# A change to a kernel

A Trainium2 kernel in raw Bass. Each change is traced through the code before it is run; then its result is given, and at the end why.

## The inputs

From the reference program:

~~~python
D_MODEL = 1024
BATCH = 1
SEQ = 512
DEPTH = 2
N_MIXERS = 2
N_A_LAYERS = (DEPTH + 1) // 2
N_B_LAYERS = DEPTH // 2
GDN_HEADS = 8
GDN_DK = 128
GDN_DV = 128
GDN_CONV = 4
GDN_CHUNK = 64
GDN_HK = GDN_HEADS * GDN_DK
GDN_HV = GDN_HEADS * GDN_DV
GDN_IN = 2 * GDN_HK + 2 * GDN_HV + 2 * GDN_HEADS
GDN_CONV_CH = 2 * GDN_HK + GDN_HV
DSW_GROUPS = ((128, 1), (512, 4), (2048, 16))
DSW_N_GROUPS = len(DSW_GROUPS)
DSW_HEADS = 8
DSW_DH = 64
DSW_HG = DSW_HEADS * DSW_DH
DSW_IN = 3 * DSW_N_GROUPS * DSW_HG
REL_BUCKETS = 32
REL_MAX_DIST = 2048
REL_HEADS = DSW_N_GROUPS * DSW_HEADS
FFN_HIDDEN = -(-8 * D_MODEL // (3 * 256)) * 256
RMS_EPS = 1e-6
HEAD_DIM = 64
ROPE_THETA = 10000.0
NORM_EPS = 1e-6
NEG = -1e30
BRANCH_W = D_MODEL // 2
N_BRANCH = 4
NSA_HEADS = BRANCH_W // HEAD_DIM
NSA_KV = 2
NSA_R = NSA_HEADS // NSA_KV
CMP_LEN = 32
CMP_STRIDE = 16
CMP_HIDDEN = 256
SEL_LEN = 64
SEL_TOPK = 16
NSA_WINDOW = 512
SEL_Q_CHUNK = 32
FORCE_BONUS = 1e3
SWA_KV = 2
Q_BLOCK = 128
def setup_inputs(seed=0):
    out = dict(first_inputs(seed))
    for name, value in second_inputs(seed + 1).items():
        if name != "x":
            out[name + "_2"] = value
    return out
def setup_inputs(seed=0):
    import zlib
    import numpy as np
    out = dict(_drawn_inputs(seed))
    spreads = {}
    factors = {'norm_mix': 2.973,
     'gdn_out_norm': 4.472,
     'dsw_q_norm': 27.738,
     'dsw_k_norm': 21.986,
     'swa_sinks_2': 200.0,
     'conv_b_2': 200.0,
     'conv_ln_b_2': 200.0,
     'ffn_conv_b_2': 69.671,
     'norm_ffn': 6.61,
     'rel_bias': 3.225,
     'norm_mix_pre_2': 4.893,
     'norm_mix_post_2': 28.946,
     'norm_ffn_pre_2': 13.969,
     'norm_ffn_post_2': 28.574,
     'nsa_cmp_pos_2': 60.165,
     'conv_ln_g_2': 64.0,
     'pool_scale_2': 11.294,
     'nsa_cmp_w1_2': 2.726}
    for name, (base, spread) in spreads.items():
        noise = np.random.default_rng([zlib.crc32(name.encode()), seed]).standard_normal(out[name].shape)
        drawn = base * np.exp(spread * noise) if base else spread * noise
        out[name] = jnp.asarray(drawn.astype(out[name].dtype))
    for name, factor in factors.items():
        out[name] = (out[name] * factor).astype(out[name].dtype)
    return out
~~~

## The kernel

This version passes the check below. Parts that the changes do not touch are left out, as marked.

~~~python
import math
from contextlib import ExitStack, contextmanager
import numpy as np
import concourse.bass as bass
from concourse import mybir
from concourse.alu_op_type import AluOpType as ALU
F32 = mybir.dt.float32
ACT = mybir.ActivationFunctionType
LOG_AND_EXP, GELU, SILU = 6, 11, 18
NEG_TOP = -3.0e38
AX = mybir.AxisListType
ds = bass.ds
P = 128
S = 512
D = 1024
KT = D // P
TT = S // P
EPS = 1e-6
# ... lines 19 to 24 stand in the diff
LEVELS = 7
WG, WH, WD = 3, 8, 64
# ... lines 27 to 31 left out
FT = F1 // P
BW = 512
IN2 = 3608
CMP_LEN, CMP_STRIDE, CMP_HID = 32, 16, 256
# ... lines 36 to 39 left out
BANK = 58
# ... lines 41 to 46 left out
def constant_tables():
    p = np.arange(P)
    row, col = p[:, None], p[None, :]
# ... lines 50 to 61 left out
    hot = []
# ... lines 63 to 71 left out
    for dil in (4, 16):
        per, i = P // (dil // 4), p % (P // (dil // 4))
        order += [(((dil * i + b * dil // 4 + p // per) % P)[:, None] == col) * 1.0 for b in range(4)]
        of_tile.append(((dil * i) // P)[:, None] == np.arange(4)[None, :])
    t["order"] = np.concatenate(order + of_tile, 1) * 1.0
    inv = (1.0 / (np.float32(10000.0) ** (np.arange(0, 64, 2, dtype=np.float32) / np.float32(64)))).astype(np.float32)
# ... lines 78 to 83 stand in the diff
    seen = [end[None, :] <= (i * P + row) for i in range(TT)]
    t["cmpadd"] = np.concatenate([np.where(m, 0.0, NEG) for m in seen], 1)
    t["cmpmul"] = np.concatenate(seen, 1) * 1.0
    t["poolinv"] = np.broadcast_to(
        np.concatenate([1.0 / np.minimum(np.arange(16) + 1, w) for w in POOLW]), (P, 64))
    return {k: np.ascontiguousarray(v, dtype=np.float32) for k, v in t.items()}
# ... lines 90 to 106 left out
class Core:
    def __init__(self, nc, ctx, ins, out):
# ... lines 109 to 116 left out
        sb = lambda name, shape: ctx.enter_context(nc.sbuf_tensor(name, shape, F32))
        self.banks = [[ctx.enter_context(nc.semaphore(f"bank{b}_{i}")) for i in range(BANK)] for b in range(2)]
# ... lines 119 to 126 left out
        self.ident = sb("ident", [P, P])
        self.ones = sb("ones", [P, P])
# ... lines 129 to 133 left out
        self.ps = ctx.enter_context(nc.psum_tensor("psum", [P, 8, 512], F32))
# ... lines 135 to 137 left out
    def const(self, name, rows=P):
        w = TABLES[name].shape[1]
        return self.ins["constants"][0:rows, PLACES[name]:PLACES[name] + w]
# ... lines 141 to 143 left out
    def stage(self, **buffers):
        self.turn ^= 1
        bank, used = self.banks[self.turn], self.banks[1 - self.turn]
        numbers = [s.num for s in used]
        assert numbers == list(range(numbers[0], numbers[0] + BANK))
        with ExitStack() as ctx:
            made = [ctx.enter_context(self.nc.sbuf_tensor(f"{k}_{self.nc.next_id()}", list(v), F32))
                    for k, v in buffers.items()]
            block = ctx.enter_context(self.nc.Block(no_gpsimd_drain=True))
            @block.gpsimd
            def _(pool):
                pool.sem_clear(range(numbers[0], numbers[-1] + 1))
            yield (block, list(bank), *made)
def stream_weights(sp, c, steps, loads, loaded, done, first=0, ahead=0):
# ... lines 158 to 182 left out
def set_up(c, ring, w_ab, resets, scalars):
    nc, ins = c.nc, c.ins
    rows = []
# ... lines 186 to 198 left out
    for layer in range(DEPTH):
        pos = ins["nsa_cmp_pos_2"]
        vectors(f"cmp_pos{layer}", (pos[layer, 0, :, :], pos[layer, 1, :, :]))
    loads, at = [], 0
# ... lines 203 to 206 left out
        for part, c0, w in parts:
# ... lines 208 to 219 left out
    with c.stage(x_rows=[P, TT, D]) as (block, sems, x_rows):
# ... lines 221 to 224 left out
        row, cond_rows = x_rows[:, 0, 0:512], c.slots[0][0:KT, 2 * D:2 * D + P]
# ... lines 226 to 322 left out
    def __init__(self, c, sems, rows=5, columns=7):
        self.c, self.rows, self.columns = c, rows, columns
# ... lines 325 to 366 left out
    def __init__(self, c, sems, diagonal, gain, shift=None, bank=0):
        self.c, self.diagonal, self.gain, self.shift, self.bank = c, diagonal, gain, shift, bank
# ... lines 369 to 393 left out
class RowStats:
    LAST = KT - 2
    def __init__(self, c, sems, square, total, bank):
        self.c, self.square, self.total, self.bank = c, square, total, bank
# ... lines 398 to 409 left out
        for j, part in enumerate(self.parts(pe)):
# ... lines 411 to 420 left out
    def root(self, act):
# ... lines 422 to 425 left out
        c.nc.scalar.activation(of, of, ACT.Exp, scale=-0.5).then_inc(self.rooted, 1)
# ... lines 427 to 439 left out
        self.loaded, self.done, self.freed, self.before = loaded, done, freed, before
# ... lines 441 to 444 left out
    def sync(self, sp, ahead=0):
# ... lines 446 to 467 left out
def project_out(c, layer, w, kt, moving, finish):
    with c.stage(square=[P, 2, S], total=[P, S]) as (block, sems, square, total):
        out = ProjectOut(c, lambda n: columns(w, n * P, P), kt, moving, sems[0:2], sems[2], sems[3])
        stats = RowStats(c, sems[4:8], square, total, FFN_BANK)
# ... lines 472 to 508 left out
        self.c, self.hidden, self.sums_in, self.sums_hidden, self.work = c, hidden, sums_in, sums_hidden, work
        self.loaded = sems[0:2]
        self.before = 0
# ... lines 512 to 515 left out
        at = {"b11": 0, "b21": 0, "b22": 1, "t3": 1}
# ... lines 517 to 524 left out
    def sync(self, sp, load_in, load_out, ahead=False):
# ... lines 526 to 574 left out
        c, nc, at = self.c, self.c.nc, slice(q * self.HALF, (q + 1) * self.HALF)
# ... lines 576 to 620 left out
        def products(s, bank, hidden, k0, kc, begin, end, folds, first=False):
# ... lines 622 to 742 left out
class LayerAhead:
    HALVES = 2 * ADA_FIRST
    def __init__(self, c, ctx, layer, tile, scratch):
        sb = lambda name, shape: ctx.enter_context(c.nc.sbuf_tensor(name, shape, F32))
        self.c, self.layer, self.scratch = c, layer, scratch
# ... lines 748 to 750 left out
        self.rows = sb("bias_rows_here", [WH, 4, 256])
    def take(self, sems, room):
        self.hot = room.rearrange("p j k n -> p (j k n)")[0:BUCKETS + 1, 0:1024].rearrange("p (g n) -> p g n", g=4)
# ... lines 754 to 786 left out
    def scale_rows(self, dve, q, u, part):
# ... lines 788 to 791 left out
        for at in (2 * part, 2 * part + 1):
            k = 4 * u + at
            row, col = self.tile[:, u, at:at + 1, :], c.cond[:, k:k + 1]
# ... lines 795 to 812 left out
        at, b = 4 * ADA_TILES * self.layer, c.column("b_ada") + 4 * ADA_TILES * self.layer
# ... lines 814 to 817 left out
def swiglu(c, layer, ahead=None):
    nc = c.nc
    w_in, w_out = c.ins["w_ffn_in"][layer, :, :], c.ins["w_ffn_out"][layer, :, :]
    with c.nc.sbuf_tensor(f"ffn_hidden{layer}", [P, FT, S], F32) as hidden:
        with c.stage(gate=[P, 2, S], up=[P, 2, S], total=[P, S], square=[P, 2, S], sums_in=[P, 3, KT // 2, S // 2],
# ... lines 823 to 829 left out
            stats = RowStats(c, sems[16:20], square, total, NORM_BANK)
# ... lines 831 to 863 left out
            def _(act):
                def gates(i, first=0):
# ... lines 866 to 948 left out
    with c.stage(x_rows=[P, TT, D]) as (block, sems, x_rows):
# ... lines 950 to 969 left out
def gdn_rows(c, layer, decay_rows, decay_cols, ring, w_ab, resets, scalars):
    nc = c.nc
    G, E, B = range(3)
    with c.stage(stacked=[P, S], work=[GH, 4, S], root=[P, S]) as (block, sems, stacked, work, root):
# ... lines 974 to 977 left out
        N, REST = len(ring), ADA_ROWS
        row = ring[1][:, 0, :]
# ... lines 980 to 992 left out
        def _(pe):
# ... lines 994 to 1003 left out
            pe.wait_ge(rows_stacked, 4)
# ... lines 1005 to 1014 left out
        def _(act):
# ... lines 1016 to 1018 left out
            link.do(nc.scalar.activation(scalars[:, 2:3], scalars[:, 0:1], ACT.Exp))
            nc.scalar.activation(scalars[:, 3:4], scalars[:, 2:3], ACT.Copy, scale=-1.0).then_inc(rate_ready, 1)
            act.wait_ge(sum_ready, 1)
            link.do(nc.scalar.activation(work[:, 1, :], work[:, 0, :], ACT.Abs))
# ... lines 1023 to 1039 stand in the diff
            norm.vector(dve)
            dve.wait_ge(c.rows_loaded, 96)
            dve.wait_ge(projected, 1)
            nc.vector.tensor_scalar(work[:, 0, :], c.ps[0:GH, 0, :], scalars[:, 1:2], None, ALU.add).then_inc(sum_ready, 1)
            dve.wait_ge(log_ready, 1)
# ... lines 1045 to 1059 stand in the diff
            ada.keep(dve, REST, row)
            ada.add_bias(dve, ADA_FIRST, REST)
# ... lines 1062 to 1068 left out
class HeadProducts(SevenProducts):
# ... lines 1070 to 1074 left out
        self.work = c.x[:, 6:8, :].rearrange("p a s -> p (a s)").rearrange("p (j n) -> p j n", j=4)
# ... lines 1076 to 1082 left out
        nc, b, at = self.c.nc, lambda j: self.block(self.c.slots[pair], j), n * 8 + 4 * pair
# ... lines 1084 to 1098 left out
    def multiply(self, pe, n, pair, which, first=False):
        c, nc, at = self.c, self.c.nc, n * 8 + 4 * pair
# ... lines 1101 to 1130 left out
        nc, p, at, step = self.c.nc, self.product, n * 8 + 4 * pair, n * 2 + pair
# ... lines 1132 to 1142 left out
    def combine_late(self, dve, n, pair, c1, c2):
        nc, p, at, step = self.c.nc, self.product, n * 8 + 4 * pair, n * 2 + pair
        u2, u3, u4 = (self.work[:, j, :] for j in range(3))
        far = slice(self.HALF, S)
# ... lines 1147 to 1149 left out
        dve.wait_ge(self.link, at + 4)
        self.put(c1, far, u4, p(self.P3))
# ... lines 1152 to 1158 stand in the diff
        kb = root[:, 1, :]
        (consts, freed, filtered, convolved, silued, squared, summed, rooted, normed,
         picked, spread, kb_ready, exponent, decayed, products, k_turned, v_turned, q_decayed, dve_link,
# ... lines 1162 to 1165 left out
        raw = [st[name][:, GH - 1, :] for name in ("qk", "lt", "kd")]
        def z(n):
# ... lines 1168 to 1174 stand in the diff
        def _(pool):
            seven.gpsimd(pool)
        @block.tensor
        def _(pe):
            def head(n, s, follow):
# ... lines 1180 to 1187 left out
                for t in range(2):
                    last = nc.tensor.matmul(c.ps[:, 4 + t, :], c.ones[:, :], square[:, t, :], start=True, stop=True)
                last.then_inc(summed, 1)
                if follow:
# ... lines 1192 to 1201 stand in the diff
                    seven.multiply(pe, n + 1, 1, (P1, P2))
                pe.wait_ge(normed, n * 2 + 2)
                for t in range(TT):
                    last = nc.tensor.transpose(c.ps[:, 5, t * P:(t + 1) * P], qkv[:, 1, t * P:(t + 1) * P], c.ident[:, :])
# ... lines 1206 to 1230 left out
            keep_busy(c, pe, 3, 2)
# ... lines 1232 to 1238 stand in the diff
                act.wait_ge(seven.combined, n * 8 + (8 if t == 2 else 4))
                nc.scalar.activation(two_qkv[:, s, t, :], raw[t], ACT.Copy,
                                     scale=c.vec[:, ds(n + (cw + 3 * 24 + t * GH), 1)]).then_inc(filtered, 1)
            def silu(n, s, t):
                act.wait_ge(convolved, n * 3 + (t + 1))
                nc.scalar.activation(two_qkv[:, s, t, :], two_qkv[:, s, t, :], ACT.Silu).then_inc(silued, 1)
# ... lines 1245 to 1251 stand in the diff
                filter_tile(n, s, 2)
                nc.scalar.activation(z(n), z(n), ACT.Silu)
            def head(n, s, follow):
                qkv = two_qkv[:, s, :, :]
# ... lines 1256 to 1262 left out
                for t in range(2):
                    nc.scalar.activation(root[:, t, :], c.ps[:, 4 + t, :], ACT.Ln, bias=c.eps[:, :]).then_inc(rooted, 1)
                for t in range(2):
                    act.wait_ge(rooted, n * 2 + t + 1)
                    nc.scalar.activation(root[:, t, :], root[:, t, :], ACT.Exp, scale=-0.5).then_inc(inverted, 1)
                act.wait_ge(spread, n + 1)
                nc.scalar.activation(st["qd"][:, ds(n, 1), :], c.ps[:, 6, :].unsqueeze(1), ACT.Exp).then_inc(grown_ready, 1)
                act.wait_ge(grown_ready, n + 1)
                nc.scalar.activation(st["ends"][:, ds(n, 1), :], st["qd"][:, ds(n, 1), GC - 1:S:GC], ACT.Copy).then_inc(ends_ready, 1)
                act.wait_ge(exponent, n + 1)
                nc.scalar.activation(decay, decay, ACT.Exp).then_inc(decayed, 1)
# ... lines 1274 to 1281 left out
        @block.vector
# ... lines 1283 to 1289 stand in the diff
                link = Links(dve, taps_link, base + tiles[0] * (GCONV - 2) if tiles[0] else base)
                for t in tiles:
                    dve.wait_ge(filtered, n * 3 + t + 1)
                    for back in range(1, GCONV):
                        ins = nc.vector.scalar_tensor_tensor(
# ... lines 1295 to 1356 left out
def gdn_core(c, layer, st, tt, uu):
# ... lines 1358 to 1360 left out
    with c.stage(levels=[P, LEVELS, P], masked=[P, 2, S], pairs=[P, 2, S], inner=[P, 2, S], scaled=[P, ADA_LATE, S],
                 stats=[P, 3, GH]) as (block, sems, levels, masked, pairs, inner, scaled, stats):
# ... lines 1363 to 1366 left out
        consts, t_begun = sems[28:30]
# ... lines 1368 to 1613 left out
        def _(dve):
# ... lines 1615 to 1626 left out
            def scale_row(i, k):
                half, at = k // (KT // 2), k % (KT // 2)
                to, row, col = scaled[:, ds(i, 1), :], tile[:, half, at:at + 1, :], c.cond[:, k:k + 1]
# ... lines 1630 to 1669 left out
            def normalise(n, f):
# ... lines 1671 to 1681 left out
                nc.vector.tensor_tensor(normed[:, f, :].rearrange("p (h d) -> p h d", d=P),
                                        c.ps[:, 2 + f, :].rearrange("p (h d) -> p h d", d=P),
                                        stats[:, 2, hs].unsqueeze(2).to_broadcast([P, HALF, P]), ALU.mult).then_inc(norm_ready, 1)
# ... lines 1685 to 1701 left out
def gated_deltanet(c, layer):
    nc = c.nc
    with ExitStack() as ctx:
        sb = lambda name, shape: ctx.enter_context(nc.sbuf_tensor(name, shape, F32))
        st = {"z": sb("silu_z", [P, GH, S]), "qd": sb("q_decayed", [P, GH, S]), "qk": sb("qk_decayed", [P, GH, S]),
              "lt": sb("l_transposed", [P, GH, S]), "kbg": sb("keys_beta_decay", [P, GH, S]),
# ... lines 1708 to 1714 stand in the diff
                gdn_rows(c, layer, rows, cols, ring, w_ab, resets, scalars)
            gdn_heads(c, st, rows, cols)
# ... lines 1717 to 1727 left out
class WindowProducts(SevenProducts):
    S1, S2, S3, S4 = 6, 7, 2, 0
    PLACE = {0: (1, 0), 1: (1, 1), 2: (0, 0), 3: (0, 1), 4: (1, 0), 6: (1, 1), 7: (0, 0)}
    def __init__(self, c, sems, h_of, work, raw):
        self.c, self.h_of, self.work, self.raw = c, h_of, work, raw
# ... lines 1733 to 1740 left out
        at = 4 * max(g - 1, 0)
# ... lines 1742 to 1748 left out
        nc, b, at = self.c.nc, lambda j: self.block(self.c.slots[m % 2], j), 4 * (m - 1)
# ... lines 1750 to 1754 left out
        nc, b, at = self.c.nc, lambda j: self.block(self.c.slots[m % 2], j), 4 * (m - 1)
# ... lines 1756 to 1758 left out
    def product(self, r):
        bank, half = self.PLACE[r]
# ... lines 1761 to 1767 left out
        c, nc, at, g = self.c, self.c.nc, 4 * (m - 1), m // (WH // 2)
# ... lines 1769 to 1790 left out
        nc, p, at = self.c.nc, self.product, 4 * (m - 1)
# ... lines 1792 to 1801 left out
        nc, p, at = self.c.nc, self.product, 4 * (m - 1)
# ... lines 1803 to 1812 left out
    for part in (1, 0, 2):
# ... lines 1814 to 1817 left out
def window_attention(c, layer, scratch, biases, o_groups, neg_max, sums, tile):
# ... lines 1819 to 1821 left out
    with c.stage(square=[P, 2, S], root=[P, 2, 8], key_root=[P, S], q_two=[P, 2, S], k_two=[P, 2, S], v_rows=[P, 2, TT, P],
                 probs=[P, 2, 2, 2 * P], probs_t=[P, 2, 4, P], gain=[P, 1], h_four=[P, KT, S],
# ... lines 1824 to 2110 left out
        def _(dve):
# ... lines 2112 to 2137 left out
            def scale_part(r):
# ... lines 2139 to 2145 left out
                for k in range(2 * b, 2 * b + 2):
                    col, row = c.cond[:, k:k + 1], tile[:, half, k % (KT // 2), :]
# ... lines 2148 to 2193 left out
    with c.stage(order=[P, WO + 8], mine=[P, 2, TT, 2, WH, TT], weights=[P, WG, TT, WH], top=[P, TT, WH], total=[P, TT, WH],
                 wide=[P, 2, WG, TT, 2, 64], part=[P, 3, S]) as (block, sems, order, mine, weights, top, total, wide, part):
        (consts, masked, ordered, dve_link, differed, exped, weighed, widened, spread, scaled, added, pool_added, next_cleared, x_back) = sems[:14]
# ... lines 2197 to 2291 left out
def dilated_attention(c, layer, ahead, scratch):
    nc = c.nc
    with ExitStack() as ctx:
        sb = lambda name, shape: ctx.enter_context(nc.sbuf_tensor(name, shape, F32))
        o_groups, o = sb("o_groups", [P, WG * 4, S]), sb("o_windows", [P, 4, S])
        neg_max, sums = sb("neg_max", [P, WG * 32]), sb("sums", [P, WG * 32])
        with nc.sbuf_tensor("biases", [P, WH, 4, P], F32) as biases:
# ... lines 2299 to 2301 left out
def layer_columns(w, layer, n0, n):
    return w.rearrange("l (k p) n -> p l k n", p=P)[:, ds(layer, 1), :, ds(n0, n)].rearrange("p l k n -> p (l k) n")
def layer_gain(c, name, layer):
    at = c.column(name)
    return lambda k: c.vec[:, ds(layer * KT + (at + k), 1)]
Q_A, KV_A, GATE_A, Q_D, KV_D, IN_B, IN_C = 0, 512, 1280, 1304, 1816, 2072, 3096
# ... lines 2308 to 2310 left out
QA0, QA1, KS, KW, VSW, KD, VD, QD0, QD1 = range(9)
# ... lines 2312 to 2316 left out
PLACE = {KD: 0, VD: 1, VSW: 2}
# ... lines 2318 to 2331 left out
    sems = c.next_sems()
# ... lines 2333 to 2342 left out
        self.c, self.sums_in, self.work, self.raw = c, sums_in, work, raw
# ... lines 2344 to 2356 left out
        nc, b, at = self.c.nc, lambda j: self.block(self.c.slots[slot], j), 4 * q
# ... lines 2358 to 2362 left out
        nc, b, at = self.c.nc, lambda j: self.block(self.c.slots[slot], j), 4 * q
# ... lines 2364 to 2374 left out
        c, nc, at = self.c, self.c.nc, 4 * q
# ... lines 2376 to 2395 left out
        nc, p, at = self.c.nc, self.product, 4 * q
# ... lines 2397 to 2412 left out
def attend(c, layer, gates, w1, o_nsa, o_swa, sums_in):
    nc, w_in = c.nc, c.ins["w_in_2"]
# ... lines 2415 to 2424 left out
    RING = 3
# ... lines 2426 to 2434 left out
    def gated_share(share, g, tiles):
        (br, pr, qt), n = tiles[0], len(tiles)
        at = br * 8 + g * 4
        if br == CMP:
            return share, gates[:, 0:n, at + 2 * pr:at + 2 * pr + 2].rearrange("p t a -> p a t")
        if n == 4:
            pairs = gates[:, qt, 8:24].rearrange("p (b x) -> p b x", b=2)[:, :, g * 4:g * 4 + 4].rearrange("p b (r a) -> p a b r", a=2)
            return share.rearrange("p a (b r) -> p a b r", b=2), pairs
        return share, gates[:, qt, at + 2 * pr:at + 2 * pr + 2 * n].rearrange("p (r a) -> p a r", a=2)
    with c.stage(w2=[P, 2, 2, 64], rope=[P, 2, S], band=[P, 2 * P], causal=[P, S],
                 cmpadd=[P, TT * NCMP], cmpmul=[P, TT * NCMP], sinks=[P, DEPTH * 8], minus_sinks=[P, DEPTH * 8],
# ... lines 2446 to 2470 stand in the diff
        @block.sync
        def _(sp):
# ... lines 2473 to 2475 left out
            def swap_halves(g, j):
                for i, t in enumerate(ROPED):
# ... lines 2478 to 2486 left out
                    sp.wait_ge(copied, g * NT + (t + 1))
# ... lines 2488 to 2494 stand in the diff
                    sp.dma_start(w1[half][64 * kv:64 * kv + 64, :, :],
                                 c.ins["nsa_cmp_w1_2"].rearrange("a v (l d) n -> d a v l n", d=64)
                                 [:, ds(layer, 1), kv, half * (CMP_LEN // 2):(half + 1) * (CMP_LEN // 2), :]
                                 .rearrange("d a l n -> d (a l) n")).then_inc(compress_loaded, 16)
# ... lines 2499 to 2504 left out
                    swap_halves(g, j)
# ... lines 2506 to 2511 stand in the diff
            pool.wait_ge(fold_ready, 2)
            nc.gpsimd.tensor_copy(fold[64:P, :], c.ident[64:P, 64:P]).then_inc(fold_ready, 1)
            pool.wait_ge(fold_ready, 3)
            nc.gpsimd.memset(causal[:, 0:S - P], 0.0).then_inc(causal_ready, 1)
            pool.wait_ge(consts, CONSTS)
            nc.gpsimd.tensor_copy(causal[:, S - P:S], band[:, P:2 * P]).then_inc(causal_ready, 1)
            for g in range(GROUPS):
# ... lines 2519 to 2526 left out
                for i, t in enumerate(ROPED):
# ... lines 2528 to 2537 left out
                    nc.gpsimd.tensor_tensor(cross[:, n % 2, :], raw[:, t, :], rope[:, 0, :], ALU.mult).then_inc(turned_with_cos, 1)
# ... lines 2539 to 2541 left out
        def _(pe):
# ... lines 2543 to 2546 left out
            def project(g, j, tiles=None):
                if tiles is None or tiles[0] == STEPS[j][0]:
                    pe.wait_ge(loaded[j % 2], g * ROUND[j % 2] + (FIRST[j % 2] if j < 2 else ROUND[j % 2]))
                if j == 2:
                    pe.wait_ge(gates_ready, 1)
# ... lines 2552 to 2565 left out
            def turn_values(g):
                for i, t in enumerate((VSW, VD)):
                    pe.wait_ge(copied, g * NT + (t + 1))
                    for tt in range(TT):
                        last = nc.tensor.transpose(c.ps[:, 4 + i, tt * P:(tt + 1) * P], raw[:, t, tt * P:(tt + 1) * P], c.ident[:, :])
                    last.then_inc(v_turned, 1)
# ... lines 2572 to 2583 stand in the diff
                pe.wait_ge(compress_loaded, 64)
                pe.wait_ge(fold_ready, 3)
                pe.wait_ge(blocks_ready, 1)
                for pos in range(0, CMP_LEN, 2):
                    for odd in range(2):
                        for kv in range(2):
                            r = slice(64 * kv, 64 * kv + 64)
# ... lines 2591 to 2612 left out
            pe.wait_ge(kc_loaded, 64)
# ... lines 2614 to 2620 left out
            turn_gates()
            compress()
# ... lines 2623 to 2629 stand in the diff
                    project(g, 2, (KD, VD))
                else:
# ... lines 2632 to 2708 left out
        def _(act):
            def const(dst, src):
                act.dma_start(dst, src).then_inc(consts, 16)
            const(rope[:, 0, :], c.const("cos"))
            const(rope[:, 1, :], c.const("sin"))
# ... lines 2714 to 2719 stand in the diff
                      c.ins["nsa_cmp_w2_2"].rearrange("a v (f p) n -> p a v f n", p=P)[:, ds(layer, 1), kv, :, :]
                      .rearrange("p a f n -> p (a f) n"))
            act.sem_inc(turned_copied, RING)
            act.sem_inc(o_copied, 1)
            act.wait_ge(consts, CONSTS)
            nc.scalar.activation(minus_sinks[:, :], sinks[:, :], ACT.Copy, scale=-1.0).then_inc(sink_negated, 1)
            for g in range(GROUPS):
# ... lines 2727 to 2733 stand in the diff
                for t in STEPS[j]:
                    if t in (KS, KD):
                        act.wait_ge(seven.combined, 4 * (2 * g + (t == KD) + 1))
                    if t in (KS, KW, KD, VD):
                        at = 4 * g + (KS, KW, KD, VD).index(t)
                        nc.scalar.activation(relay[:, at:at + 1], c.eps[:, :], ACT.Copy).then_inc(copied, 1)
                        continue
# ... lines 2741 to 2746 stand in the diff
            copy_projected(0, 1)
            act.wait_ge(hid_turned, 1)
            nc.scalar.activation(hidden_t[:, :, :, :].rearrange("p a b n -> p (a b n)"), c.ps[:, 2, 0:4 * GROUPS * NCMP],
                                 ACT.Gelu_apprx_tanh).then_inc(hid_back, 1)
            load_table(nc, act, LOG_AND_EXP)
            for g in range(GROUPS):
                for j in range(2 if g == 0 else 0, 3):
                    copy_projected(g, j)
                def copy_sums(o):
                    for pr in range(2):
                        nc.scalar.activation(o[:, ds(g * 2 + pr, 1), :], c.ps[:, 6 + pr, :], ACT.Copy).then_inc(o_copied, 1)
                for t in range(NR + 2):
                    if t >= 2:
                        u = t - 2
                        w, tiles = rounds[u]
                        rows, n, at = min(w, P), len(tiles) * key_tiles(w), 2 * (u % RING)
                        act.wait_ge(turned, g * NR + (u + 1 + RING))
                        act.wait_ge(attended, g * NR + (u + 1))
                        nc.scalar.activation(probs_t[0:rows, u % 2, :, 0:n, :],
                                             c.ps[0:rows, at:at + 2, 0:n * P].rearrange("p a (j n) -> p a j n", j=n),
                                             ACT.Copy).then_inc(turned_copied, 1)
# ... lines 2768 to 2770 left out
                    if t < NR:
# ... lines 2772 to 2774 left out
                        for a in range(2):
                            for i in range(len(tiles)):
                                st = stats[:, :, t % RING, a, i:i + 1]
                                last = nc.scalar.activation(probs[:, t % RING, a, i * w:(i + 1) * w],
                                                            c.ps[:, 2 * (t % RING) + a, i * w:(i + 1) * w], ACT.Exp,
                                                            scale=(-1.0 if negated(t) else 1.0), bias=st[:, 0, :], accum_out=st[:, 1, :])
                        last.then_inc(exped, 1)
                        if t >= NSA_ROUNDS:
                            rest = stats[:, 3, t % RING, :, 0:2]
                            nc.scalar.activation(rest, rest, ACT.Exp).then_inc(sink_ready, 1)
                    if t == 0:
                        for i in range(2):
                            act.wait_ge(v_turned, g * 2 + (i + 1))
                            nc.scalar.activation(v_rows[:, i, :, :], c.ps[:, 4 + i, :].rearrange("p (t n) -> p t n", t=TT),
                                                 ACT.Copy).then_inc(v_ready, 1)
# ... lines 2790 to 2794 left out
        def _(dve):
# ... lines 2796 to 2798 left out
            dve.wait_ge(consts, CONSTS)
            dve.wait_ge(sink_negated, 1)
            dve.wait_ge(kc_copied, GROUPS)
            line = raw[:, 0, :]
            strided = bass.AP(tensor=line.tensor, offset=line.offset,
                              ap=[list(line.ap[0]), [1, CMP_LEN], [S, GROUPS], [CMP_STRIDE, NCMP]])
# ... lines 2805 to 2812 stand in the diff
            dve.wait_ge(cmp_done, 1)
            nc.vector.tensor_copy(k_all[:, :], c.ps[:, 2, 0:GROUPS * NCMP])
            nc.vector.tensor_copy(v_all[:, :, :].rearrange("p g n -> p (g n)"), c.ps[0:NCMP, 2, P:2 * P]).then_inc(all_ready, 1)
            dve.wait_ge(all_ready, 1)
            for g in range(GROUPS):
                dve.wait_ge(o_copied, g * 4 + 1)
                nc.vector.tensor_copy(k_cmp[:, :], k_all[:, ds(g * NCMP, NCMP)])
                nc.vector.tensor_copy(v_cmp[:, :], v_all[:, ds(g, 1), :].rearrange("p a n -> p (a n)")).then_inc(cmp_ready, 1)
# ... lines 2821 to 2837 left out
                dve.wait_ge(causal_ready, 2)
                for t in range(NR + 1):
# ... lines 2840 to 2873 left out
                    if t >= 1:
# ... lines 2875 to 2885 left out
                        if br != SWA and n > 1:
# ... lines 2887 to 2890 left out
                            ins = nc.vector.tensor_tensor(p, p, st[:, 2, :, :].unsqueeze(3).to_broadcast([P, 2, n, w]), ALU.mult)
# ... lines 2892 to 2900 left out
                        if br == CMP:
# ... lines 2902 to 2904 left out
                            ins = nc.vector.tensor_tensor(p, p, cmpmul[:, 0:NCMP].unsqueeze(1).to_broadcast([P, 2, NCMP]), ALU.mult)
                        ins.then_inc(weighed, 1)
class SevenSteps(SevenProducts):
    def __init__(self, c, sems, loaded, done, sums_in, work):
        self.c, self.loaded, self.done, self.sums_in, self.work = c, loaded, done, sums_in, work
# ... lines 2910 to 2917 left out
    def operand(self, name, k):
        N = KT // 2
# ... lines 2920 to 2978 left out
def conv_pool_gates(c, layer, o_conv, o_pool, gates, sums_in):
    nc, w_in, w_gate = c.nc, c.ins["w_in_2"], c.ins["w_gate_2"]
    CT = BW // P
    PAD, PPAD = CONVW - 1, POOLW[-1] - 1
    GLU, POOL, SEVEN, STEPS = CT, CT // 2, 20, 22
    FIRST_GATE = GLU + POOL
    with c.stage(padded=[P, CT, PAD + S], windows=[P, 2, PPAD + S], poolinv=[P, 64],
                 sig=[P, 2, S], w_mix=[P, CT, P], work=[P, 3, S // 2]) as (
            block, sems, padded, windows, poolinv, sig, w_mix, work):
        square, root = padded, sig[:, 0, :]
# ... lines 2989 to 3086 left out
        def _(act):
# ... lines 3088 to 3101 left out
            def copy_mix(t):
                act.wait_ge(mixed, t + 1)
                nc.scalar.activation(o_pool[:, t, :], c.ps[:, 6 + t % 2, :], ACT.Copy,
                                     scale=c.vec[:, ds(layer * CT + (c.column("pool_scale_2") + t), 1)]).then_inc(mix_copied, 1)
# ... lines 3106 to 3169 left out
class AddNormed:
# ... lines 3171 to 3174 left out
    def __init__(self, c, sems, out, gain, square, total, diagonal, next_norm=True):
# ... lines 3176 to 3267 left out
    def finish_vector(self, dve):
# ... lines 3269 to 3272 left out
        def scale(k):
# ... lines 3274 to 3395 left out
    N, BANK, POOL = KT // 2 - 1, 5, 4
# ... lines 3397 to 3413 left out
        nc.scalar.activation(self.z(n), y, ACT.Copy, scale=self.post(n)).then_inc(self.late_kept, 1)
# ... lines 3415 to 3441 left out
    at = (2 * D if n < KT // 2 else 0) + n % 2 * D
# ... lines 3443 to 3448 left out
    with c.stage(square=[P, 2, 3, HS], total=[P, 3, HS], diagonal=[P, 2, HS]) as (block, sems, square, total, diagonal):
# ... lines 3450 to 3643 left out
        with c.stage(raw=[P, 2, 2, S], u=[P, 2, 2, S], square=[P, 2, 3, S], total=[P, 3, S], root=[P, S],
                     sums_hidden=[P, 3, FT // 2, S // 2], work=[P, 3, S // 2]) as (
                block, sems, raw, u, square, total, root, sums_hidden, work):
# ... lines 3647 to 3731 left out
    for layer in range(DEPTH):
# ... lines 3733 to 3771 left out
~~~

## The check

Each version is built for the chip and then run in the instruction-level simulator with its race detector on. The run must end, and the outputs must be finite and agree with the reference within bounds. A version can fail by a data race, a semaphore race, a deadlock, NaN or inf, wrong values, a read of memory that it has not written, or a refusal by the build. The simulator fills memory that was never written with NaN and refuses most reads of bytes that still belong to an earlier tile.

## Change 1, to the kernel above

~~~diff
--- before.py
+++ after.py
@@ -19,6 +19,7 @@
 NEG = -1e30
 DEPTH = 2
 GH, GDK, GCONV, GC = 8, 128, 4, 128
+BETA_ROWS = slice(32, 40)
 GHK = GH * GDK
 GCH = 3 * GHK
 NCH = S // GC
@@ -78,6 +79,7 @@
     ang = np.arange(S, dtype=np.float32)[None, :] * inv[p % 32][:, None]
     t["cos"] = np.cos(ang)
     t["sin"] = np.sin(ang) * np.where(p % 64 < 32, -1.0, 1.0)[:, None]
+    t["gatefold"] = (row % 32 == np.arange(24)[None, :]) * 1.0
     t["swap"] = ((row // 64 == col // 64) & ((row - col) % 64 == 32)) * 1.0
     t["band"] = np.concatenate([np.where(col > row, 0.0, NEG), np.where(col <= row, 0.0, NEG)], 1)
     end = np.arange(NCMP) * CMP_STRIDE + CMP_LEN - 1
@@ -1023,17 +1025,18 @@
             link.do(nc.scalar.activation(work[:, 1, :], work[:, 1, :], ACT.Exp, scale=-1.0))
             nc.scalar.activation(work[:, 1, :], work[:, 1, :], ACT.Ln, bias=1.0).then_inc(log_ready, 1)
             act.wait_ge(scanned, 1)
-            nc.scalar.activation(decay_rows[:, E, :], decay_rows[:, G, :], ACT.Exp).then_inc(e_ready, 1)
+            nc.scalar.activation(decay_rows[0:GH, E, :], decay_rows[0:GH, G, :], ACT.Exp).then_inc(e_ready, 1)
             act.wait_ge(rest_ready, 1)
             act.wait_ge(cleared, 1)
             nc.scalar.activation(stacked[96:96 + GH, :], work[:, 3, :], ACT.Exp).then_inc(rows_stacked, 1)
             act.wait_ge(projected, 1)
-            nc.scalar.activation(decay_rows[:, B, :], c.ps[64:64 + GH, 1, :], ACT.Sigmoid).then_inc(beta_ready, 1)
+            nc.scalar.activation(decay_rows[0:GH, B, :], c.ps[64:64 + GH, 1, :], ACT.Sigmoid).then_inc(beta_ready, 1)
             act.wait_ge(beta_ready, 1)
-            nc.scalar.activation(stacked[32:32 + GH, :], decay_rows[:, B, :], ACT.Copy).then_inc(rows_stacked, 1)
+            nc.scalar.activation(stacked[32:32 + GH, :], decay_rows[0:GH, B, :], ACT.Copy).then_inc(rows_stacked, 1)
+            nc.scalar.activation(decay_rows[BETA_ROWS, B, :], decay_rows[0:GH, B, :], ACT.Copy)
             act.wait_ge(be_ready, 1)
             nc.scalar.activation(stacked[64:64 + GH, :], work[:, 2, :], ACT.Copy).then_inc(rows_stacked, 1)
-            nc.scalar.activation(stacked[0:GH, :], decay_rows[:, G, :], ACT.Copy).then_inc(rows_stacked, 1)
+            nc.scalar.activation(stacked[0:GH, :], decay_rows[0:GH, G, :], ACT.Copy).then_inc(rows_stacked, 1)
         @block.vector
         def _(dve):
             link = Links(dve, dve_link)
@@ -1045,15 +1048,15 @@
             link.do(nc.vector.scalar_tensor_tensor(work[:, 0, :], work[:, 0, :], 0.0, work[:, 1, :], ALU.max, ALU.add))
             dve.wait_ge(rate_ready, 1)
             link.do(nc.vector.tensor_scalar(work[:, 0, :], work[:, 0, :], scalars[:, 3:4], None, ALU.mult))
-            nc.vector.tensor_tensor_scan(decay_rows[:, G, :], resets[:, :], work[:, 0, :], 0.0,
+            nc.vector.tensor_tensor_scan(decay_rows[0:GH, G, :], resets[:, :], work[:, 0, :], 0.0,
                                          ALU.mult, ALU.add).then_inc(scanned, 1)
             dve.wait_ge(scanned, 1)
-            g = decay_rows[:, G, :].rearrange("h (n t) -> h n t", t=GC)
+            g = decay_rows[0:GH, G, :].rearrange("h (n t) -> h n t", t=GC)
             nc.vector.tensor_tensor(work[:, 3, :].rearrange("h (n t) -> h n t", t=GC),
                                     g[:, :, GC - 1:GC].to_broadcast([GH, NCH, GC]), g, ALU.subtract).then_inc(rest_ready, 1)
             dve.wait_ge(e_ready, 1)
             dve.wait_ge(beta_ready, 1)
-            nc.vector.tensor_tensor(work[:, 2, :], decay_rows[:, B, :], decay_rows[:, E, :], ALU.mult).then_inc(be_ready, 1)
+            nc.vector.tensor_tensor(work[:, 2, :], decay_rows[0:GH, B, :], decay_rows[0:GH, E, :], ALU.mult).then_inc(be_ready, 1)
             dve.wait_ge(turned, 1)
             nc.vector.tensor_copy(decay_cols[:, :, :].rearrange("p t (q h) -> p t q h", h=GH),
                                   c.ps[:, 2, :].rearrange("p (t q n) -> p t q n", t=TT, q=4)[:, :, :, 0:GH])
@@ -1152,7 +1155,7 @@
 def gdn_heads(c, st, decay_rows, decay_cols):
     nc = c.nc
     G, E, B = range(3)
-    with c.stage(two_qkv=[P, 2, 3, S], root=[P, 2, S], picks=[GH, 2, P], hot=[GH, GH], chunkmask=[P, P]) as (
+    with c.stage(two_qkv=[P, 2, 3, S], root=[P, 2, S], picks=[BETA_ROWS.stop, 2, P], hot=[BETA_ROWS.stop, GH], chunkmask=[P, P]) as (
             block, sems, two_qkv, root, picks, hot, chunkmask):
         square = root
         decay = root[:, 0, :].rearrange("p (t n) -> p t n", t=TT)
@@ -1168,7 +1171,8 @@
             return st["z"][:, ds(n, 1), :].rearrange("p a s -> p (a s)")
         @block.sync
         def _(sp):
-            sp.dma_start(hot[:, :], c.const("hot8", GH)).then_inc(consts, 16)
+            for at in (slice(0, GH), BETA_ROWS):
+                sp.dma_start(hot[at, :], c.const("hot8", GH)).then_inc(consts, 16)
             sp.dma_start(chunkmask[:, :], c.const("chunkmask")).then_inc(consts, 16)
             seven.sync(sp)
         @block.gpsimd
@@ -1192,10 +1196,10 @@
                     seven.multiply(pe, n + 1, 0, (P6, P7, P4))
                 else:
                     keep_busy(c, pe, 3, 2)
-                pe.wait_ge(picked, n + 1)
+                pe.wait_ge(picked, n * 2 + 2)
                 pe.wait_ge(rooted, n * 2 + 1)
-                for r, bank in ((G, 6), (B, 4)):
-                    last = nc.tensor.matmul(c.ps[:, bank, :], picks[:, s, :], decay_rows[:, r, :], start=True, stop=True)
+                for r, bank, at in ((G, 6, slice(0, GH)), (B, 4, BETA_ROWS)):
+                    last = nc.tensor.matmul(c.ps[:, bank, :], picks[at, s, :], decay_rows[at, r, :], start=True, stop=True)
                 last.then_inc(spread, 1)
                 if follow:
                     seven.multiply(pe, n + 1, 0, (P5, P3))
@@ -1232,7 +1236,7 @@
         @block.scalar
         def _(act):
             cw = c.column("gdn_conv")
-            act.wait_ge(consts, 32)
+            act.wait_ge(consts, 48)
             def filter_tile(n, s, t):
                 if t == 0:
                     act.wait_ge(freed, n + 1)
@@ -1245,7 +1249,8 @@
             def begin(n, s):
                 filter_tile(n, s, 0)
                 filter_tile(n, s, 1)
-                nc.scalar.activation(picks[:, s, :], c.ones[0:GH, :], ACT.Copy, scale=hot[:, ds(n, 1)]).then_inc(picked, 1)
+                for at in (slice(0, GH), BETA_ROWS):
+                    nc.scalar.activation(picks[at, s, :], c.ones[at, :], ACT.Copy, scale=hot[at, ds(n, 1)]).then_inc(picked, 1)
                 load_table(nc, act, SILU)
                 silu(n, s, 0)
                 silu(n, s, 1)
@@ -1283,7 +1288,7 @@
         def _(dve):
             cw = c.column("gdn_conv")
             dve.sem_inc(freed, 2)
-            dve.wait_ge(consts, 32)
+            dve.wait_ge(consts, 48)
             def convolve(n, s, tiles):
                 qkv = two_qkv[:, s, :, :]
                 base = n * TAPS_LINKS
@@ -1708,7 +1713,7 @@
               "kd": sb("keys_to_end", [P, GH, S]), "vb": sb("values_beta", [P, GH, S]),
               "ends": sb("decay_of_chunks", [P, GH, NCH])}
         ring = [st[name][:, :, :] for name in ("z", "qd", "qk", "lt", "kbg", "kd", "vb")]
-        with nc.sbuf_tensor("decay_rows", [GH, 3, S], F32) as rows, nc.sbuf_tensor("decay_cols", [P, TT, 4 * GH], F32) as cols:
+        with nc.sbuf_tensor("decay_rows", [BETA_ROWS.stop, 3, S], F32) as rows, nc.sbuf_tensor("decay_cols", [P, TT, 4 * GH], F32) as cols:
             with (nc.sbuf_tensor("w_decay", [P, KT, 2 * GH], F32) as w_ab, nc.sbuf_tensor("resets", [GH, S], F32) as resets,
                   nc.sbuf_tensor("decay_scalars", [GH, 4], F32) as scalars):
                 set_up(c, ring, w_ab, resets, scalars)
@@ -2446,25 +2451,26 @@
                  raw=[P, NT, S], turned_q=[P, 7, S], cross=[P, 2, S], blocks=[P, CMP_LEN, 64], fold=[P, 64],
                  hidden=[P, 2, CMP_HID], hidden_t=[P, 2, 2, GROUPS * NCMP], k_all=[P, GROUPS * NCMP],
                  v_all=[NCMP, GROUPS, 64], k_cmp=[P, NCMP], v_cmp=[NCMP, 64], v_rows=[P, 2, TT, P],
-                 probs=[P, RING, 2, S], probs_t=[P, 2, 2, TT, P], stats=[P, 4, RING, 2, TT], gate_w=[P, KT, 24],
-                 work=[P, 3, S // 2], relay=[P, 8]) as (
+                 probs=[P, RING, 2, S], probs_t=[P, 2, 2, TT, P], stats=[P, 4, RING, 2, TT], gate_w=[P, KT, 32],
+                 gate_fold=[P, 24], work=[P, 3, S // 2], relay=[P, 8]) as (
             block, sems, w2, rope, band, causal, cmpadd, cmpmul, sinks, minus_sinks, raw, roped, cross, blocks, fold,
-            hidden, hidden_t, k_all, v_all, k_cmp, v_cmp, v_rows, probs, probs_t, stats, gate_w, work, relay):
+            hidden, hidden_t, k_all, v_all, k_cmp, v_cmp, v_rows, probs, probs_t, stats, gate_w, gate_fold, work, relay):
         (w0_loaded, w1_loaded, consts, projected, copied, crossed, turned_with_cos, rotated, v_turned, v_ready,
          blocks_ready, hid_done, hid_ready, cmp_done, cmp_ready, scored, masked, topped, maxed, exped, sink_ready,
          summed, inverse_ready, weighed, turned, turned_copied, attended, o_copied, sink_negated, whole_seen,
          kc_done, kc_copied, hid_turned, hid_back, all_ready, fold_ready) = sems[:36]
         swap_landed = sems[36:39]
         norm = Norm(c, sems[39:43], None, layer_gain(c, "norm_mix_pre_2", layer), bank=NORM_BANK)
-        kc_loaded, compress_loaded, gates_done, squashed, gates_turned, gates_ready, gate_w_loaded, share_ready, causal_ready = sems[43:52]
-        gate_rows = raw[0:24, QD0, :]
+        kc_loaded, compress_loaded, gates_done, parts_copied, gates_turned, gates_ready, gate_w_loaded, share_ready, causal_ready = sems[43:52]
+        gate_w_cleared = sems[BANK - 1]
+        gate_rows = raw[:, QD0, :]
         loaded = (w0_loaded, w1_loaded)
         seven = AttendProducts(c, sems[52:58], sums_in, work, raw)
         kc_weights = compressed_weights(c)
         after = c.next_sems()
         ahead = SevenSteps(c, after[CONV_SUMS], (after[LOAD0], after[LOAD1]), None, sums_in, None)
         assert (w0_loaded.num, w1_loaded.num, kc_loaded.num) == tuple(sems[i].num for i in (LOAD0, LOAD1, KC_LOADED))
-        CONSTS = 16 * 8
+        CONSTS = 16 * 9
         SWAP = 16 * 4
         FIRST = (16 * DMAS[0], 16 * DMAS[1])
         ROUND = (16 * (DMAS[0] + DMAS[2]), 16 * (DMAS[1] + DMAS[3]))
@@ -2488,7 +2494,8 @@
                     for block_of in range(4):
                         to, at = 32 * block_of, 32 * (block_of ^ 1)
                         sp.dma_start(roped[to:to + 32, i, :], raw[at:at + 32, t, :]).then_inc(swap_landed[i % 3], 16)
-            sp.dma_start(gate_w[:, :, :], layer_columns(w_in, layer, GATE_A, 24)).then_inc(gate_w_loaded, 16)
+            sp.wait_ge(gate_w_cleared, 1)
+            sp.dma_start(gate_w[:, :, 0:24], layer_columns(w_in, layer, GATE_A, 24)).then_inc(gate_w_loaded, 16)
             load(0, 1)
             for kv in range(2):
                 for half in range(2):
@@ -2506,6 +2513,7 @@
             first_conv_weights(c, sp, layer, projected, GROUPS * 4 + 1)
         @block.gpsimd
         def _(pool):
+            nc.gpsimd.memset(gate_w[:, :, :], 0.0).then_inc(gate_w_cleared, 1)
             nc.gpsimd.memset(blocks[:, :, GROUPS * NCMP:64], 0.0).then_inc(fold_ready, 1)
             pool.wait_ge(fold_ready, 1)
             nc.gpsimd.tensor_copy(fold[0:64, :], c.ident[0:64, 0:64]).then_inc(fold_ready, 1)
@@ -2572,12 +2580,14 @@
             def gate_products():
                 pe.wait_ge(gate_w_loaded, 16)
                 for k in range(KT):
-                    last = nc.tensor.matmul(c.ps[0:24, 2, :], gate_w[:, k, :], c.h[:, k, :], start=(k == 0), stop=(k == KT - 1))
+                    part = slice(32 * (k % 4), 32 * (k % 4) + 32)
+                    last = nc.tensor.matmul(c.ps[part, 2, :], gate_w[:, k, :], c.h[:, k, :], start=(k < 4), stop=(k >= KT - 4))
                 last.then_inc(gates_done, 1)
             def turn_gates():
-                pe.wait_ge(squashed, 1)
+                pe.wait_ge(parts_copied, 1)
+                pe.wait_ge(consts, CONSTS)
                 for t in range(TT):
-                    last = nc.tensor.transpose(c.ps[:, 3, t * 24:(t + 1) * 24], gate_rows[:, t * P:(t + 1) * P], c.ident[0:24, 0:24])
+                    last = nc.tensor.matmul(c.ps[:, 3, t * 24:(t + 1) * 24], gate_rows[:, t * P:(t + 1) * P], gate_fold[:, :], start=True, stop=True)
                 last.then_inc(gates_turned, 1)
             def compress():
                 pe.wait_ge(consts, CONSTS)
@@ -2623,7 +2633,7 @@
             for g in range(GROUPS):
                 project(g, 1)
                 if g == 0:
-                    pe.wait_ge(squashed, 1)
+                    pe.wait_ge(parts_copied, 1)
                     fold_hidden()
                     project(g, 2, (VSW,))
                     compressed_keys()
@@ -2714,6 +2724,7 @@
             const(band[:, :], c.const("band"))
             const(cmpadd[:, :], c.const("cmpadd"))
             const(cmpmul[:, :], c.const("cmpmul"))
+            const(gate_fold[:, :], c.const("gatefold"))
             const(sinks[:, :], c.ins["swa_sinks_2"].rearrange("l h -> (l h)").partition_broadcast(P))
             for kv in range(2):
                 const(w2[:, kv, :, :],
@@ -2727,7 +2738,7 @@
                 act.wait_ge(kc_done, g + 1)
                 nc.scalar.activation(raw[:, g, :], c.ps[:, 6 + g, :], ACT.Copy).then_inc(kc_copied, 1)
             act.wait_ge(gates_done, 1)
-            nc.scalar.activation(gate_rows, c.ps[0:24, 2, :], ACT.Sigmoid).then_inc(squashed, 1)
+            nc.scalar.activation(gate_rows, c.ps[:, 2, :], ACT.Copy).then_inc(parts_copied, 1)
             act.wait_ge(blocks_ready, 1)
             def copy_projected(g, j):
                 act.wait_ge(projected, g * 4 + (j + 3))
@@ -2741,6 +2752,8 @@
                     nc.scalar.activation(raw[:, t, :], c.ps[:, BANK_OF[t], :], ACT.Copy,
                                          scale=(0.125 if t in WIDE else 1.0)).then_inc(copied, 1)
             copy_projected(0, 0)
+            act.wait_ge(gates_turned, 1)
+            nc.scalar.activation(gates[:, :, :], c.ps[:, 3, 0:TT * 24].rearrange("p (t n) -> p t n", t=TT), ACT.Sigmoid).then_inc(gates_ready, 1)
             act.wait_ge(hid_done, 1)
             nc.scalar.activation(hidden[:, :, :], c.ps[:, 6:8, 0:CMP_HID], ACT.Copy).then_inc(hid_ready, 1)
             load_table(nc, act, GELU)
@@ -2805,8 +2818,6 @@
             nc.vector.tensor_tensor(blocks[:, :, 0:GROUPS * NCMP].rearrange("p l (g n) -> p l g n", g=GROUPS), strided,
                                     c.vec[:, ds(layer * CMP_LEN + pos_at, CMP_LEN)].unsqueeze(2).unsqueeze(3)
                                     .to_broadcast([P, CMP_LEN, GROUPS, NCMP]), ALU.add).then_inc(blocks_ready, 1)
-            dve.wait_ge(gates_turned, 1)
-            nc.vector.tensor_copy(gates[:, :, :], c.ps[:, 3, 0:TT * 24].rearrange("p (t n) -> p t n", t=TT)).then_inc(gates_ready, 1)
             dve.wait_ge(hid_done, 1)
             seven.sum_h(dve)
             seven.combine_pair(dve, 0, projected, 4, KS)
~~~

### Trace

1. The diff, in order.
- `BETA_ROWS = slice(32, 40)`; new constant table `gatefold`, [128, 24].
- gdn_rows: `decay_rows` accesses cut to rows 0:8; a new ACT copy into rows 32:40 of B.
- gdn_heads: `picks` and `hot` grow to 40 partitions; one more `consts` DMA; `picked` counts two per head; the two spread matmuls use rows 0:8 and 32:40, banks 6 and 4.
- `consts` waits go from 32 to 48 on ACT and DVE; `decay_rows` becomes [40, 3, S].
- attend: `gate_w` widens to 32 columns and is cleared by GpSimd; `gate_fold` is new; `squashed` becomes `parts_copied`; `gate_w_cleared = sems[BANK - 1]`; `gate_rows` takes 128 partitions; CONSTS becomes 16 * 9.
- gate_products uses four column strips of bank 2; turn_gates multiplies by `gate_fold` into bank 3; the Sigmoid stays on ACT but moves behind the turn, and the write of `gates` with `gates_ready` moves from DVE to ACT.

2. Beta rows. ACT waits `beta_ready` 1 before copying rows 0:8 to `stacked`; the new copy to `decay_rows[BETA_ROWS, B, :]` follows, so its source is complete. It carries no increment. Its reader is PE in gdn_heads, another stage, with the end of gdn_rows' block between them. Partitions 0:8 to 32:40 is the same shift that `stacked[32:32 + GH, :]` takes. The DVE product reads B and E both from partition 0. No fault is seen here.

3. Who fills `picks[32:40]` and `hot[32:40]`? The sync loop runs `at = 0:8`, then `32:40`, each loading the 8-row `hot8`; with `chunkmask` that is 48, which both printed waits ask for. ACT writes `picks[at, s, :]` from `c.ones[at, :]` with scale `hot[at, ...]`, all starting on one partition. After begin(0) `picked` is 2, after begin(3) 8, after begin(7) 16; PE asks for n * 2 + 2 = 2, 8, 16. Counts close.

4. Spread matmuls. K = 8 at partition 0, then at 32, both operands starting together, so row tiles 0 and 32. The Trainium skill's PSUM page warns that different row tiles may not write one bank at once; these write banks 6 and 4. Bank 4 is freed by `rooted` n * 2 + 1. TensorE page: matmuls complete in program order, so `spread` on the last one covers both.

5. Gate products. k = 0..3 write partitions 0:32, 32:64, 64:96, 96:128 with start=True; k = 4..7 write the same four with start=False, stop=True. Does a later start wipe an earlier strip? By the PSUM page the zero region is one bank by the quadrants written, so k = 1 clears only quadrant 1. All 128 rows get written, as each gate_w slice has 32 columns, with 24:32 zero from the memset. Output start partitions of 0/32/64/96 are column tiles that the skill allows.

6. Folding. `gate_rows[:, t*P:(t+1)*P]` is [128, 128], `gate_fold` [128, 24], so out is [128, 24]: for gate n it adds partitions n, n+32, n+64, n+96. The Sigmoid now follows the full sum, as it must. The four column ranges 0:24 to 72:96 lie in bank 3 and nothing accumulates across them.

7. CONSTS. ACT's loads are cos, sin, band, cmpadd, cmpmul, gatefold, sinks and two w2: nine, 144. PE waits `consts` at CONSTS before reading `gate_fold`.

8. Deadlock by moving the Sigmoid? ACT runs copy_projected(0, 0), then waits `gates_turned`. PE's turn_gates needs `parts_copied`, which ACT issues earlier, and `consts`. PE's project(g, 2) needs `gates_ready`, while ACT's copy_projected(0, 2) comes after it. DVE loses its `gates_turned` wait, and nothing printed on DVE is needed by turn_gates. No cycle in the printed lines.

9. DVE's reads of `gates` were behind its own copy; now ACT writes it. The shares are taken in rounds that follow ACT's `exped` increments, which ACT issues after the Sigmoid, and ScalarE's queue is strict FIFO. DVE's exact wait lines are left out, but the dataflow needs the exponentials first.

10. The clearing semaphore. GpSimd: `memset(gate_w...).then_inc(gate_w_cleared, 1)`; SP: `sp.wait_ge(gate_w_cleared, 1)`, then the DMA into columns 0:24; PE waits `gate_w_loaded` 16. As a chain this orders memset, load, read. Which semaphore is it? BANK = 58, so indices run 0..57 and `sems[BANK - 1]` is `sems[57]`. The printed allocation is `sems[:36]`, `sems[36:39]`, `sems[39:43]`, `sems[43:52]`, and `AttendProducts(c, sems[52:58], sums_in, work, raw)`. The last slice is 52, 53, 54, 55, 56, 57. Index 57 is therefore already handed to `seven`.

11. Is the sixth semaphore of that slice in use? The body that unpacks it is left out. The slice is cut to exactly six and ends exactly at BANK, the bank's size, so the passing code allots 57 to the products. `seven` synchronises several engines (sum_h and combine_pair on DVE, `seven.combined` waited on by ACT at 4, 8, ...). With an extra +1 from the GpSimd memset, any wait on semaphore 57 for value v can be met by v - 1 of its own increments, and SP's wait for 1 can be met by an increment of `seven` instead of the memset. Two engines' unordered increments then satisfy one wait.

12. What else would follow from that? A consumer in `seven` could start one step early, a data race behind the semaphore race; the count exceeds rather than falls short, so no wait hangs. The detector would meet the doubtful wait itself first.

13. Weighing. The row and column strips, counts of `picked` and `consts`, the fold and the ACT move all close on printed lines. What remains is `sems[57]` having two owners, `gate_w_cleared` and the last of `seven`'s six. Its use inside `seven` is not printed, so a pass stays possible if that member is idle. The forecast is a semaphore race on that shared semaphore.

Verdict before the run: it fails with a semaphore race (chance of passing: 27 in 100).

### Result

The version failed with a data race.

~~~text
RaceCondition: Single-core race (core 0)
READ(weight_slot1) without proper synchronization with prior op WRITE(weight_slot1) which is Pool instruction #468, but this READ is only synchronized with Pool instructions through #465.
Prior Instruction I-10226 :  PL TensorTensor wait:S[bank0_1]>=64 out=[dt.float32@weight_slot1_set+3072:[[4096, 128], [1, 512]]] in=[dt.float32@weight_slot1_set+1024:[[4096, 128], [1, 512]], dt.float32@weight_slot1_set+1536:[[4096, 128], [1, 512]]] op=AluOpType.add  update:S[bank0_57]++1
Current Instruction I-10228 :  PL TensorTensor wait:S[bank0_57]>=1 out=[dt.float32@weight_slot1_set+3584:[[4096, 128], [1, 512]]] in=[dt.float32@weight_slot1_set+3072:[[4096, 128], [1, 512]], dt.float32@weight_slot1_set:[[4096, 128], [1, 512]]] op=AluOpType.subtract  update:S[bank0_57]++1
~~~

## Trying a fix

Steps 10 to 12 found it: `bank0_57` is both `gate_w_cleared` and the last of `sems[52:58]`. The `gate_w` memset's increment lets I-10228's wait for 1 pass before I-10226 has written `weight_slot1`. The clear needs another count; `fold_ready`, extended to 4, leaves existing waits alone.

~~~diff
--- before.py
+++ after.py
@@ -2463,5 +2463,4 @@
         norm = Norm(c, sems[39:43], None, layer_gain(c, "norm_mix_pre_2", layer), bank=NORM_BANK)
         kc_loaded, compress_loaded, gates_done, parts_copied, gates_turned, gates_ready, gate_w_loaded, share_ready, causal_ready = sems[43:52]
-        gate_w_cleared = sems[BANK - 1]
         gate_rows = raw[:, QD0, :]
         loaded = (w0_loaded, w1_loaded)
@@ -2495,5 +2494,5 @@
                         to, at = 32 * block_of, 32 * (block_of ^ 1)
                         sp.dma_start(roped[to:to + 32, i, :], raw[at:at + 32, t, :]).then_inc(swap_landed[i % 3], 16)
-            sp.wait_ge(gate_w_cleared, 1)
+            sp.wait_ge(fold_ready, 4)
             sp.dma_start(gate_w[:, :, 0:24], layer_columns(w_in, layer, GATE_A, 24)).then_inc(gate_w_loaded, 16)
             load(0, 1)
@@ -2514,5 +2513,4 @@
         @block.gpsimd
         def _(pool):
-            nc.gpsimd.memset(gate_w[:, :, :], 0.0).then_inc(gate_w_cleared, 1)
             nc.gpsimd.memset(blocks[:, :, GROUPS * NCMP:64], 0.0).then_inc(fold_ready, 1)
             pool.wait_ge(fold_ready, 1)
@@ -2521,4 +2519,5 @@
             nc.gpsimd.tensor_copy(fold[64:P, :], c.ident[64:P, 64:P]).then_inc(fold_ready, 1)
             pool.wait_ge(fold_ready, 3)
+            nc.gpsimd.memset(gate_w[:, :, :], 0.0).then_inc(fold_ready, 1)
             nc.gpsimd.memset(causal[:, 0:S - P], 0.0).then_inc(causal_ready, 1)
             pool.wait_ge(consts, CONSTS)
~~~

Semaphore 57 returns to the products alone. GpSimd waits for `fold_ready` 3 before the clear raises it to 4, so PE's wait for 3 is not disturbed, and SP's load waits for 4. GpSimd waits for nothing of SP before that point, so no cycle arises. The remaining risk is a hidden fault in the moved Sigmoid, the strips of bank 2 or the wider `gate_rows`; it weighs less than the closed fault. Chance of passing: 80 in 100.

The patched version passed the check.

The run confirms that the patched version passes the check; it was not run on a chip. The patch cures the fault and keeps the change's clear. It adds some order: SP's `gate_w` load, and what SP issues behind it, now also waits for the `blocks` memset and both copies into `fold`, which that load does not need. The printed lines show no second place to mend.

## Why change 1 failed

The deciding rule, as the message applies it: a Pool read of an earlier Pool write counts as ordered only through a wait or an explicit drain that covers that write. Before the change nothing printed raised index 57 outside the products, and `gate_w` was loaded whole, with no clear to count.

Harm on a chip is unclear (not run). Both operands start at partition 0 and span 128 partitions, so each Q7 core reads only its own writes, while the Trainium skill's GPSIMD page warns of different cores. Other waiters on 57 are not printed.

The trace in hindsight. Steps 10 and 11 found the shared semaphore; step 12 chose the wrong first failure. It says "The detector would meet the doubtful wait itself first", with no ground given, and step 13 carries that into its forecast of a semaphore race.

Step 11 rests it on "Two engines' unordered increments". The message shows only Pool raising 57, and the memset is Pool's. It is the first line of `def _(pool)`, so it takes the first count. Unless a left-out line raises 57 on another engine, that also removes step 11's claim that an increment of `seven` could satisfy SP's wait for 1 instead of the memset.

With one ordered source and one count too many, a wait is met early. That leaves the access that step 12 itself named as the consequence, which is a data race. The code that shows on which engine `AttendProducts` uses 57 is left out, but the memset's place was printed.

Step 9 closed on "the dataflow needs the exponentials first", which names no wait.

To carry over. When a change takes a semaphore by index, check every slice of the same bank for that index. Then list which engine makes each increment: an extra count from the same queue, ahead of the others, can satisfy a later wait early, and where that wait guarded data it can show as a data race.
